# A change to a kernel

A Trainium2 kernel in Tile. Each change is traced through the code before it is run; then its result is given, and at the end why.

## The inputs

From the reference program:

~~~python
D_MODEL = 1024
BATCH = 1
SEQ = 512
DEPTH = 1
CHUNK = 64
N_META = 16
QBLK = 128
SB_HEADS = 8
SB_HEAD_DIM = D_MODEL // SB_HEADS
DF_HEADS = 8
DF_HEAD_DIM = D_MODEL // (2 * DF_HEADS)
SB_W = SB_HEADS * SB_HEAD_DIM
DF_QK_W = DF_HEADS * 2 * DF_HEAD_DIM
DF_V_W = DF_HEADS * 2 * DF_HEAD_DIM
IN_W = 3 * SB_W + 2 * DF_QK_W + DF_V_W
D_FF = -(-(8 * D_MODEL) // (3 * 256)) * 256
EPS = 1e-6
kernel_name = 'hybrid_stickbreak_diffattn_block'
_drawn_inputs = setup_inputs
def setup_inputs(seed: int = 0) -> dict:
    key = jax.random.key(seed)
    ks = jax.random.split(key, 20)
    f32 = jnp.float32
    nrm = lambda k, shape, scale: (jax.random.normal(k, shape, f32) * scale)
    gain = lambda k, shape: 1.0 + 0.05 * jax.random.normal(k, shape, f32)
    return {
        'x': jax.random.normal(ks[0], (BATCH, SEQ, D_MODEL), f32),
        'meta': nrm(ks[1], (N_META, D_MODEL), 1.0),
        'norm_mix_g': gain(ks[2], (DEPTH, D_MODEL)),
        'w_in': nrm(ks[3], (DEPTH, D_MODEL, IN_W), D_MODEL ** -0.5),
        'w_gate': nrm(ks[4], (DEPTH, D_MODEL, 2 * D_MODEL), D_MODEL ** -0.5),
        'b_gate': nrm(ks[5], (DEPTH, 2 * D_MODEL), 0.1),
        'lam_q1': nrm(ks[6], (DEPTH, DF_HEAD_DIM), 0.1),
        'lam_k1': nrm(ks[7], (DEPTH, DF_HEAD_DIM), 0.1),
        'lam_q2': nrm(ks[8], (DEPTH, DF_HEAD_DIM), 0.1),
        'lam_k2': nrm(ks[9], (DEPTH, DF_HEAD_DIM), 0.1),
        'subln_g': gain(ks[10], (DEPTH, 2 * DF_HEAD_DIM)),
        'w_br_sb': nrm(ks[11], (DEPTH, SB_W, D_MODEL), SB_W ** -0.5),
        'w_br_df': nrm(ks[12], (DEPTH, DF_V_W, D_MODEL), DF_V_W ** -0.5),
        'w_out': nrm(ks[13], (DEPTH, D_MODEL, D_MODEL), D_MODEL ** -0.5),
        'norm_ffn_g': gain(ks[14], (DEPTH, D_MODEL)),
        'w_ffn_gate': nrm(ks[15], (DEPTH, D_MODEL, D_FF), D_MODEL ** -0.5),
        'w_ffn_up': nrm(ks[16], (DEPTH, D_MODEL, D_FF), D_MODEL ** -0.5),
        'w_ffn_down': nrm(ks[17], (DEPTH, D_FF, D_MODEL), D_FF ** -0.5),
        'norm_final_g': gain(ks[18], (D_MODEL,)),
    }
def setup_inputs(seed=0):
    import zlib
    import numpy as np
    out = dict(_drawn_inputs(seed))
    spreads = {}
    factors = {'lam_q1': 172.336, 'lam_k2': 200.0, 'lam_k1': 8.0}
    for name, (base, spread) in spreads.items():
        noise = np.random.default_rng([zlib.crc32(name.encode()), seed]).standard_normal(out[name].shape)
        drawn = base * np.exp(spread * noise) if base else spread * noise
        out[name] = __import__('jax').numpy.asarray(drawn.astype(out[name].dtype))
    for name, factor in factors.items():
        out[name] = (out[name] * factor).astype(out[name].dtype)
    return out
~~~

## The kernel

This version passes the check below. Parts that the changes do not touch are left out, as marked.

~~~python
import math
from contextlib import ExitStack
import concourse.bass as bass
import concourse.tile as tile
from concourse import mybir
from concourse.masks import make_identity
from concourse._compat import with_exitstack
F32 = mybir.dt.float32
F32R = mybir.dt.float32r
BF16 = mybir.dt.bfloat16
AF = mybir.ActivationFunctionType
ALU = mybir.AluOpType
AX = mybir.AxisListType
P = 128
D = 1024
SEQ = 512
NM = 16
L = NM + SEQ
KT = D // P
# ... lines 20 to 22 left out
NQ = SEQ // P
DFF = 2816
NFF = DFF // P
# ... lines 26 to 36 left out
def block_kernel(ctx: ExitStack, tc: tile.TileContext, x, meta, norm_mix_g, w_in, w_gate, b_gate,
# ... lines 38 to 44 left out
    wpool = ctx.enter_context(tc.tile_pool(name="wpool", bufs=4))
    xtp = ctx.enter_context(tc.tile_pool(name="xtp", bufs=1))
    small = ctx.enter_context(tc.tile_pool(name="small", bufs=4))
    ps_z = ctx.enter_context(tc.tile_pool(name="ps_z", bufs=2, space=PSUM))
    ps_mm = ctx.enter_context(tc.tile_pool(name="ps_mm", bufs=4, space=PSUM))
    def mm_tile():
        return ps_mm.tile([P, 512], F32, tag="mm", name="mm")
    def tr_tile():
        return ps_mm.tile([P, 512], F32, tag="mm", name="tr")
# ... lines 54 to 60 left out
    def split(hi, lo, src, lo_eng=None, hi_copy=None, after=None):
        cast["last"] = (hi_copy or nc.scalar.copy)(hi, src)
# ... lines 63 to 69 left out
    def cols(key, view, c0):
        stream.append((key, view, c0, P, 0, KT))
    def rows(key, view, c0, k0):
        stream.append((key, view, c0, 512, k0, k0 + 2))
# ... lines 74 to 98 left out
    OUT = (("a11", "b11", 0), ("s1", "t1", 2), ("s2", "t2", 0), ("s4", "b22", 2), ("s3", "t3", 0), ("a12", "b21", 1),
           ("a22", "t4", 0))
    out_at = {"a11": (0, 0), "a12": (4, 0), "a21": (0, 512), "a22": (4, 512)}
    for w, _, _ in OUT:
        for k0 in (0, 2):
# ... lines 104 to 108 left out
    for f in range(NFF):
        cols(("fg", f), w_fg, f * P)
        cols(("fu", f), w_fu, f * P)
    NK = NFF // 2
    DK = range(0, NK, 2)
    w_sum = {(n, k0): sums_dram.tile([P, 2, 512], F32, name=f"d{n}_{k0}") for n in ("s1", "s2", "s3", "s4") for k0 in DK}
    raw_at = {"a11": (0, 0), "a12": (NK, 0), "a21": (0, 512), "a22": (NK, 512)}
    DOWN = (("a11", "b11", 0), ("a12", "b21", 1), ("s1", "t1", 2), ("s2", "t2", 0), ("s4", "b22", 2), ("s3", "t3", 0),
            ("a22", "t4", 0))
    for w, _, _ in DOWN:
        for k0 in DK:
            if w in raw_at:
                k, c0 = raw_at[w]
                stream.append((("down", w, k0), w_fd, c0, 512, k + k0, k + min(k0 + 2, NK)))
            else:
                stream.append((("down", w, k0), w_sum[w, k0], 0, 512, 0, min(2, NK - k0)))
# ... lines 125 to 128 left out
    def sum_jobs(raw, kept, ks):
        return [lambda to=to, of=of, k0=k0, i=i: summed_in(kept(to, k0), (raw if of[0] == "a" else kept)(of, k0), i > 3)
                for i, (to, of) in enumerate((("s1", "a21"), ("s2", "a11"), ("s3", "a21"), ("s4", "a12"),
                                              ("s1", "a22"), ("s3", "a11"), ("s2", "s1"), ("s4", "s2")))
# ... lines 133 to 154 left out
    def stage_one():
# ... lines 156 to 158 left out
        key, view, c0, cw, k0, k1 = stream[n]
# ... lines 160 to 172 left out
                st = wpool.tile([P, 1024 // cw, cw], F32, tag="wst", bufs=3, name="wst")[:, 0:k1 - k0]
            else:
                st = fpools["slots"][:, slot, 0:k1 - k0]
        staged.append(st)
# ... lines 177 to 183 left out
        k, _, _, cw, k0, k1 = stream[n]
        loaded[k] = tuple(wpool.tile([P, 1024 // cw, cw], F32R, tag=t, name=t)[:, 0:k1 - k0] for t in ("wh", "wl"))
        return loaded[k]
    def generic(n):
        wh, wl = parts(n)
        split(wh, wl, staged[n], nc.gpsimd if n < 3 else None, after="qy" if n == first_down else None)
# ... lines 190 to 192 left out
        return tuple(wpool.tile([P, KT, P], F32R, tag=t, name=t) for t in ("wh", "wl"))
    def c1(f, g, u, pool, bufs):
        wh, wl = chunk()
# ... lines 196 to 203 left out
        wh, wl = chunk()
# ... lines 205 to 207 left out
    def c3(f, g, u, pool, bufs):
        nc.vector.tensor_tensor(u[:, K1], g[:, K1], u[:, K1], op=ALU.add)
        wh, wl = chunk()
        split(wh, wl, u)
        ops[f, "s3"], ops[f, "a22"] = (wh[:, K1], wl[:, K1]), (wh[:, K2], wl[:, K2])
# ... lines 213 to 215 left out
        wh, wl = chunk()
# ... lines 217 to 219 left out
    for n in range(START, first_ffn):
# ... lines 221 to 224 left out
        for fn in fns:
            prep_at[key if fn is generic else (fn, key[0:2])] = len(prep)
            prep.append((fn, n if fn is generic else key[0:2]))
# ... lines 228 to 239 left out
        at = at_of[key]
# ... lines 241 to 253 left out
        (wh, wl), (ah, al) = w, act
        mm3(ps, [(wh[:, k], wl[:, k], ah[:, k, tok], al[:, k, tok]) for k in range(*ks)], ks[0] == 0, ks[1] == KT)
    def halves(key, act, tok, evac, by_token=False):
        cell = {}
        def piece(hf):
            if hf == 0:
                cell["ps"] = mm_tile()
            cs = slice(hf * 256, (hf + 1) * 256)
            proj(cell["ps"][:, cs], weights(key), act, slice(tok.start + cs.start, tok.start + cs.stop))
# ... lines 263 to 275 left out
    xtp.tile([P, 48], F32, name="pad_x")
    xT_h = xtp.tile([P, KT, XP], F32R, tag="xT_h", name="xT_h")
    xT_l = xtp.tile([P, KT, XP], F32R, tag="xT_l", name="xT_l")
# ... lines 279 to 282 left out
    y_part = {n: [ydram.tile([P, SEQ], F32, name=f"{n}_{f}") for f in range(KT)] for n in ("y_sb", "y_df")}
    mid = ExitStack()
    opool = mid.enter_context(tc.tile_pool(name="opool", bufs=2))
    def gate_tile(br):
        return opool.tile([P, XP], F32, tag=f"sg{br}", name="sg")[:, 0:SEQ]
# ... lines 288 to 312 left out
        nc.vector.tensor_scalar(v, ss, scale, EPS if more is None else more, op0=ALU.mult, op1=ALU.add)
# ... lines 314 to 328 left out
    ALL = slice(0, SEQ)
    att = ExitStack()
    ap_ = att.enter_context(tc.tile_pool(name="att", bufs=1))
# ... lines 332 to 346 left out
    def product(f, w, t, ps, start):
        (wh, wl), (th, tl) = ops[f, w], t
        mm3(ps, [(wh[:, k], wl[:, k], th[:, k], tl[:, k]) for k in range(4)], start, True, True)
    H1, H2 = slice(0, HL), slice(HL, L)
    xsum = {}
    def seven_units(f, vT, k_neg):
# ... lines 353 to 355 left out
        def run(w, t, i, start):
            prepare(prep_at[{"a": c1, "s": c2}[w[0]] if w in ("a11", "a12", "s1", "s2") else c4 if w == "s4" else c3, f] + READY)
            product(f, w, xsum[t], e[i], start)
        def u1():
# ... lines 360 to 363 left out
            with tc.high_priority(offset=EVAC):
                nc.scalar.copy(qq[0][:, 0], e[0])
                nc.vector.tensor_tensor(vT[:, H1], e[1], qq[0][:, 0], op=ALU.add)
        def u2():
            run("s2", "t2", 0, False)
            with tc.high_priority(offset=EVAC):
                nc.scalar.copy(qq[0][:, 1], e[0])
            run("s1", "t1", 2, True)
        def u3():
            run("s3", "t3", 0, False)
            with tc.high_priority(offset=EVAC):
                nc.scalar.copy(qq[1][:, 0], e[0])
                nc.vector.scalar_tensor_tensor(qq[1][:, 1], e[2], -1.0, qq[1][:, 0], op0=ALU.mult, op1=ALU.subtract)
                k_neg(qq[1][:, 1], H2, 1.0)
        def u4():
            run("a22", "t4", 0, False)
# ... lines 380 to 391 left out
    def sum_units():
# ... lines 393 to 395 left out
        for i, n in enumerate(("t1", "t2", "t3", "t4")):
# ... lines 397 to 399 left out
        def steps(ks):
            f = {n: opool.tile([P, 2, HL], F32, tag=f"sg{i % 2}", name="f_" + n) for i, n in enumerate(("t1", "t2", "t3", "t4"))}
# ... lines 402 to 416 left out
            def s2():
                whole("t4", "b21")
                nc.vector.tensor_tensor(f["t4"], f["t2"], f["t4"], op=sub)
                cut("t2", -1.0)
                for n in ("t1", "t3", "t4"):
# ... lines 422 to 424 left out
    def v_units(key, d):
        vT = d["vT"] = ap_.tile([P, L], F32, tag="vT", bufs=1, name="vT")
        def turn():
# ... lines 428 to 434 left out
            nc.scalar.copy(vh, pv[:, 0:3])
            nc.vector.tensor_tensor(vl, pv[:, 0:3], vh.bitcast(F32), op=ALU.subtract)
            nc.scalar.copy(vf[:, 0], pt[:, 3 * P:4 * P])
            nc.scalar.copy(v_s.rearrange("p (t q) -> p t q", q=32)[:, :, 32 - NM:32],
                           vT[:, NM:L].rearrange("p (t q) -> p t q", q=P)[:, :, P - NM:P])
            nc.tensor.transpose(p5[:, 0:P], v_s, ident)
            nc.scalar.copy(vf[:, 1], p5[:, 0:P])
            d["v"] = (vf, vh, vl)
        return kv_units(key, lambda ps, s: nc.scalar.copy(vT[:, s], ps)), turn
    def attn_out(blocks, d, lo_rows):
# ... lines 445 to 449 left out
        def turned():
# ... lines 451 to 456 left out
            for j, pt in enumerate(banks):
                n = 512 - j * P
                c = slice(off[j], off[j] + n)
                nc.scalar.copy(a_h[:, c], pt[:, 0:n])
                nc.vector.tensor_tensor(a_l[:, c], pt[:, 0:n], a_h[:, c].bitcast(F32), op=ALU.subtract)
            nc.scalar.copy(a_f, z1[:, 1, 0:P])
# ... lines 463 to 478 left out
    def sb_units(h):
        d = {}
        qh = ap_.tile([P, SEQ], F32R, tag="qh", name="qh")
        ql = ap_.tile([P, SEQ], F32R, tag="ql", name="ql")
# ... lines 483 to 494 left out
    def sb_head(h, d, o_h, o_l):
# ... lines 496 to 507 left out
        for z, n in ((zA, 416), (zB, HL)):
# ... lines 509 to 521 left out
            res.append(sf)
# ... lines 523 to 528 left out
        nc.scalar.copy(o_h, ps)
        nc.vector.tensor_tensor(o_l, ps, o_h.bitcast(F32), op=ALU.subtract)
    def df_units(h):
        d = {}
        hs = (slice(0, 64), slice(64, 128))
        if h % 2:
            both = opool.tile([P, 4 * L + 2 * SEQ], F32R, tag="y_df", name="dqk", bufs=1)
            q = [both[:, 4 * L + c * SEQ:4 * L + (c + 1) * SEQ] for c in range(2)]
            k = [both[:, 2 * c * L:2 * (c + 1) * L].rearrange("p (a l) -> p a l", a=2) for c in range(2)]
        else:
            q = [ap_.tile([P, SEQ], F32R, tag=("qh", "ql")[c], name=f"dq{c}") for c in range(2)]
# ... lines 540 to 558 left out
    def df_head(h, d, o_h, o_l):
# ... lines 560 to 614 left out
        of = ap_.tile([P, SEQ], F32, tag="of", name="of")
        sq = ap_.tile([P, SEQ], F32, tag="sq", name="sq")
        sqh = ap_.tile([P, SEQ], F32R, tag="a_h", name="sqh")
        sql = ap_.tile([P, SEQ], F32R, tag="a_l", name="sql")
        nc.scalar.copy(of, ps)
        eng = nc.gpsimd if h < NH - 1 else nc.vector
        eng.tensor_tensor(sq, of, of, op=ALU.mult)
        split(sqh, sql, sq, lo_eng=eng)
        def norm():
# ... lines 624 to 629 left out
            nc.vector.tensor_tensor(of, of, sq, op=ALU.mult)
            nc.scalar.activation(o_h, of, AF.Copy, scale=g_sub)
            nc.vector.scalar_tensor_tensor(o_l, of, g_sub, o_h.bitcast(F32), op0=ALU.mult, op1=ALU.subtract)
        late.append(norm)
    def y_units(name, i, o):
        def unit(fs):
            wh, wl = weights((name, i))
            for f in fs:
                ps = mm_tile()
                cs = slice(f % 4 * P, (f % 4 + 1) * P)
                mm3(ps, [(wh[:, k, cs], wl[:, k, cs], o[0][:, k], o[1][:, k]) for k in range(2)])
                if y_out:
                    ys = y_out[0][:, y_count[0] % KT]
                elif y_count[0] % 2:
                    ys = ap_.tile([P, SEQ], F32, tag="ys", bufs=2, name="ys")
# ... lines 645 to 647 left out
                nc.scalar.copy(ys, ps)
# ... lines 649 to 658 left out
    g_part = [ydram.tile([P, SEQ], F32, name=f"g_{br}") for br in range(2)]
# ... lines 660 to 700 left out
    def warm_up(n, to=ps_w, w=512):
        for i in range(n):
            nc.tensor.matmul(to[:, 0:w], lhsT=warm_w[i % 2], rhs=warm[:, 0:w], start=True, stop=True)
# ... lines 704 to 710 left out
    def squares(t, a, on_act):
        if a == 0:
            sums[t] = [small.tile([P, 1], F32, tag=f"ss{i}", name="ss", bufs=2) for i in range(2)]
        half, to = xs[:, t, a * 512:(a + 1) * 512], sums[t][a]
        if on_act:
            nc.scalar.activation(junk[0], half, AF.Square, accum_out=to)
        else:
            nc.vector.tensor_tensor_reduce(junk[1], half, half, scale=1.0, scalar=0.0, op0=ALU.mult, op1=ALU.add,
                                           accum_out=to)
        if a == 0:
            nc.vector.tensor_scalar(to, to, 1.0 / D, EPS, op0=ALU.mult, op1=ALU.add)
# ... lines 722 to 733 left out
    def evac_x(half, k):
        cs = slice(NM + half * 256, NM + (half + 1) * 256)
        p = tb[k % 4][:, k // 4 * 256:(k // 4 + 1) * 256]
        nc.scalar.activation(xT_h[:, k, cs], p, AF.Copy, scale=g_mix[:, k:k + 1])
        nc.vector.scalar_tensor_tensor(xT_l[:, k, cs], p, g_mix[:, k:k + 1], xT_h[:, k, cs].bitcast(F32),
# ... lines 739 to 741 left out
    def split_part(n, a, b, hi=nc.scalar.copy, lo=nc.gpsimd.tensor_tensor):
        wh, wl = loaded[stream[n][0]]
# ... lines 744 to 828 left out
    for br in range(2):
        name, head = (("y_sb", sb_head), ("y_df", df_head))[br]
        if br:
            nc.gpsimd.memset(a_s, 0.0)
            y_out.append(xtp.tile([P, KT, SEQ], F32, tag="y_sb", name="y_out"))
        for h in range(NH):
# ... lines 835 to 839 left out
            if h % 2 == 0:
                o = [opool.tile([P, 2, SEQ], F32R, tag=t, name=t) for t in ("o_h", "o_l")]
# ... lines 842 to 876 left out
    for sg in sg0 + sg1:
        behind(nc.scalar.activation(sg, sg, AF.Sigmoid), "norm")
    att.close()
    mgp = mid.enter_context(tc.tile_pool(name="mgp", bufs=1))
    mg_h = mgp.tile([P, KT, SEQ], F32R, name="mg_h")
    mg_l = mgp.tile([P, KT, SEQ], F32R, name="mg_l")
    def y_back(f):
        got = []
        for name in ("y_sb", "y_df"):
            y = mgp.tile([P, SEQ], F32, tag=name, name=name, bufs=2)
            nc.sync.dma_start(y, y_part[name][f])
            got.append(y)
        return got
    T1, T2 = slice(0, 256), slice(256, 512)
    tp_ctx = ExitStack()
    tp = tp_ctx.enter_context(tc.tile_pool(name="tp", bufs=1, side="right"))
    tsum = {n: tuple(tp.tile([P, 4, 256], F32R, name=f"{n}_{c}") for c in "hl") for n in ("t1", "t2", "t4")}
# ... lines 894 to 897 left out
    def cut(to, k, src, scale=1.0):
        th, tl = (v[:, k] for v in to)
# ... lines 900 to 902 left out
    def merge_sums(f, m):
        k = f % 4
        b11, b12 = mf[:, k, T2], mf[:, k, T1]
        if f < 4:
            split(mg_h[:, f, T2], mg_l[:, f, T2], b11)
            nc.vector.tensor_tensor(b11, b11, b12, op=sub)
            split(*(v[:, k] for v in tsum["t1"]), b11)
        else:
            b21, b22 = m[:, T2], m[:, T1]
            nc.vector.tensor_tensor(b11, b11, b22, op=add)
            cut(tsum["t2"], k, b11, -1.0)
            def rest():
                split(mg_h[:, f], mg_l[:, f], m)
                nc.vector.tensor_tensor(b12, b22, b12, op=sub)
                split(mg_h[:, k, T1], mg_l[:, k, T1], b12)
                nc.vector.tensor_tensor(b21, b11, b21, op=sub)
                split(*(v[:, k] for v in tsum["t4"]), b21)
            if f < KT - 1:
                rest()
            else:
                last_sums.append(rest)
    merge_order = [1, 2, 0, *range(3, KT)]
    ys = [y_back(f) for f in merge_order[:2]]
    for i, f in enumerate(merge_order):
        sg = (sg0, sg1)[i] if i < 2 else [gate_tile(br) for br in range(2)]
        if i + 2 < KT:
            ys.append(y_back(merge_order[i + 2]))
        for br, y in enumerate(ys[i]):
            if f == 0:
                nc.sync.dma_start(sg[br], g_part[br])
                nc.scalar.activation(sg[br], sg[br], AF.Sigmoid)
            elif f > 2:
                for u in gate(br, f, sg[br], AF.Sigmoid):
                    u()
            gated = nc.vector.tensor_tensor(sg[br], sg[br], y, op=ALU.mult)
# ... lines 938 to 941 left out
        m = mf[:, f] if f < 4 else sg[0]
        merged = nc.vector.tensor_tensor(m, sg[0], sg[1], op=ALU.add)
# ... lines 944 to 951 left out
    hT_h, hT_l = (xtp.tile([P, KT, SEQ], F32R, tag=t, name=n)
                  for t, n in (("xT_h", "hT_h"), ("xT_l", "hT_l")))
    hT = (hT_h, hT_l)
    otok = dict(tsum, b11=tuple(v[:, K1, T2] for v in (mg_h, mg_l)), t3=tuple(v[:, K1, T1] for v in (mg_h, mg_l)),
                b21=tuple(v[:, K2, T2] for v in (mg_h, mg_l)), b22=tuple(v[:, K2, T1] for v in (mg_h, mg_l)))
    tsum = dict(tsum)
    tsum["t3"] = tuple(v[:, K1, T2] for v in hT)
    for n, k, t in (("b11", K1, T1), ("b21", K2, T1), ("b22", K2, T2)):
        tsum[n] = tuple(v[:, k, t] for v in hT)
# ... lines 961 to 965 left out
    def turned(tp_):
        cs = slice(tp_ * 256, (tp_ + 1) * 256)
        banks = [z_tile() for _ in range(2)]
        for k in range(0, KT, 2):
# ... lines 970 to 974 left out
            for i in range(2):
                g = g_ffn[:, k + i:k + i + 1]
                p = pt[:, i * 256:(i + 1) * 256]
                nc.scalar.activation(hT_h[:, k + i, cs], p, AF.Copy, scale=g)
                nc.vector.scalar_tensor_tensor(hT_l[:, k + i, cs], p, g, hT_h[:, k + i, cs].bitcast(F32),
# ... lines 980 to 985 left out
                x, y = (bf[0][0], bf[0][1]) if k < 4 else (bf[0][1], bf[1][1])
                cast["bf"] = nc.vector.scalar_tensor_tensor(y[:, k % 4], p, g_ffn[:, k:k + 1], x[:, k % 4], op0=ALU.mult, op1=ALU.subtract)
    def block_sums():
        (b11, b12), (b21, b22) = bf
        sub, add = ALU.subtract, ALU.add
        for n, v in (("t1", b12), ("t2", b22)):
            th, tl = tsum[n]
            nc.scalar.activation(th, v, AF.Copy, scale=-1.0)
            nc.vector.scalar_tensor_tensor(tl, v, -1.0, th.bitcast(F32), op0=ALU.mult, op1=sub)
        nc.vector.tensor_tensor(b11, b22, b11, op=sub)
        nc.vector.tensor_tensor(b21, b22, b21, op=sub)
        for n, v in (("t3", b11), ("t4", b21)):
            split(*tsum[n], v)
    def done(t):
        normed(t)
        if t == 2:
            turned(0)
    e1 = [mm_tile() for _ in range(2)]
    acc = [[mm_tile() for _ in range(2)], e1, [z_tile()[:, 0] for _ in range(2)]]
    def out_steps(i, t):
        w, b, e = OUT[i]
        ah, al = otok[b]
        q = slice(t * P, (t + 1) * P)
        for k in range(4):
            wh, wl = weights(("out", w, k // 2 * 2))
            mm3(acc[e][t], [(ah[:, k, q], al[:, k, q], wh[:, k % 2], wl[:, k % 2])],
                k == 0 and w in ("a11", "s1", "a12"), k == 3, True)
    def to_out(t, half, ps, op, last=False):
        cs = slice(half * 512, (half + 1) * 512)
        with tc.high_priority(offset=EVAC):
            nc.vector.tensor_tensor(hres[:, t, cs], hres[:, t, cs], ps, op=op)
        if last:
            sq = mgp.tile([P, 512], F32, tag="y_sb", bufs=2, name="sq")
            s0, s1 = ssq[t][:, 0:1], ssq[t][:, 1:2]
            nc.scalar.activation(sq, hres[:, t, cs], AF.Square, accum_out=(s1 if half else s0))
            if half == 0:
                nc.vector.tensor_scalar(s0, s0, 1.0 / D, EPS, op0=ALU.mult, op1=ALU.add)
            else:
                done(t)
    for i in range(5):
        for t in range(2):
            out_steps(i, t)
            if (i, t) == (1, 0):
                prepare(prep_at["out", "s2", 2])
                last_sums.pop()()
            ps = acc[OUT[i][2]][t]
            if i == 0:
                to_out(2 + t, 0, ps, add)
            elif i == 1:
                to_out(t, 1, ps, sub)
            elif i == 2:
                to_out(t, 0, ps, add)
            elif i == 3:
                to_out(t, 0, ps, add, True)
            else:
                to_out(t, 1, ps, sub, True)
    for t in range(2):
        out_steps(5, t)
        to_out(2 + t, 0, acc[1][t], add, True)
        out_steps(6, t)
        to_out(2 + t, 1, acc[0][t], sub, True)
    early = [mm_tile() for _ in range(4)]
    plain = [(n, f) for f in range(2) for n in ("fg", "fu")]
    def early_products(blocks, tok):
        for i in blocks:
            proj(early[i][:, tok], weights(plain[i]), hT, tok)
    early_products((0, 1), T1)
    bank = {}
    def rows_of(f):
        return f, staged[at_of["fg", f]], staged[at_of["fu", f]] if len(staged) > at_of["fu", f] else None, fpools.get("w"), 2
    def first(f):
        bank[f] = [mm_tile()[:, 0:256], mm_tile()[:, 0:256]]
        product(f, "a11", tsum["b11"], bank[f][0], True)
        product(f, "a12", tsum["b21"], bank[f][1], True)
    turned(1)
    early_products((2, 3), T1)
    early_products(range(4), T2)
    stage(at_of["fg", 2] + 1)
    block_sums()
    c1(*rows_of(2))
    use_table("silu_and_others")
    mid.close()
    with tc.tile_pool(name="ffn", bufs=1) as fp:
        aT = fp.tile([P, NFF, SEQ], F32, name="aT")
        gF = fp.tile([P, D], F32, name="gF")
        nc.gpsimd.dma_start(gF, norm_final_g.rearrange("(o d) -> o d", o=1).broadcast_to([P, D]))
# ... lines 1072 to 1077 stand in the diff
        jobs += [(generic, n) for n in range(first_down, len(stream))]
        made = {"n": 0}
        def ready(upto):
            for fn, f in jobs[made["n"]:upto]:
                if fn is not generic:
                    stage(at_of["fu", f] + 1)
                else:
                    stage(f + 3)
                fn(*((f,) if fn is generic else rows_of(f)))
                if fn is c4:
                    stage(at_of["fu", f] + 6)
            made["n"] = max(made["n"], upto)
        def at_job(fn, f):
            return jobs.index((fn, f))
        def quarter(name, bufs=2):
            return fw.tile([P, 256], F32, tag=name, bufs=bufs, name=name)
        def first_out(f):
            e1, e2 = bank[f]
            sg = fw.tile([P, SEQ], F32, tag="sg", bufs=2, name="sg")
            bank[f] = e1, e2, z_tile()[:, 0, 0:256], sg
            with tc.high_priority(offset=EVAC):
                q1 = quarter("q1")
                nc.scalar.copy(q1, e1)
                nc.vector.tensor_tensor(sg[:, T1], e2, q1, op=ALU.add)
            nc.scalar.activation(sg[:, T1], sg[:, T1], AF.Silu)
        def second(f):
            e1, e2, e3, sg = bank[f]
            qx, qy = quarter("qx"), quarter("qy")
            product(f, "s2", tsum["t2"], e1, False)
            with tc.high_priority(offset=EVAC):
                cast["qx"] = nc.scalar.copy(qx, e1)
            ready(at_job(c3, f) + 2)
            product(f, "s1", tsum["t1"], e3, True)
            product(f, "s3", tsum["t3"], e1, False)
            with tc.high_priority(offset=EVAC):
                cast["qy"] = nc.scalar.copy(qy, e1)
                nc.vector.tensor_tensor(qy, e3, qy, op=ALU.add)
            return qx, qy
# ... lines 1116 to 1122 stand in the diff
                product(f, "s4", tsum["b22"], e3, False)
                with tc.high_priority(offset=EVAC):
                    nc.vector.tensor_tensor(sg[:, T2], e3, qx, op=ALU.add)
                nc.scalar.activation(sg[:, T2], sg[:, T2], AF.Silu)
                nc.vector.scalar_tensor_tensor(aT[:, f, T2], qy, -1.0, sg[:, T2], op0=ALU.mult, op1=ALU.mult)
            for half in (up, gate_and_up) if f < NFF - 1 else (gate_and_up, up):
                half()
        for f in range(2):
            sg = fw.tile([P, SEQ], F32, tag="sg", bufs=2, name="sg")
            nc.scalar.activation(sg, early[2 * f], AF.Silu)
            nc.vector.tensor_tensor(aT[:, f], early[2 * f + 1], sg, op=ALU.mult)
        with tc.high_priority(offset=EVAC):
            ready(1)
        first(2)
        first_out(2)
        dw, acts = None, []
        order_of = [(w, b, e, k0) for w, b, e in DOWN for k0 in DK]
        pair = {"b11": (0, T1), "b21": (NK, T1), "b22": (NK, T2), "t1": (0, T1), "t3": (0, T2), "t4": (NK, T1)}
        part = {}
        def block(b, k0):
            n = min(2, NK - k0)
            if b == "t2":
                return part["t2"][:, k0:k0 + n]
            k, cs = pair[b]
            return aT[:, k + k0:k + k0 + n, cs]
        def act_parts(upto):
            for i in range(len(acts), min(len(order_of), upto)):
                _, b, _, k0 = order_of[i]
                n = min(2, NK - k0)
                pool, tag, bufs = ((dw, "da", 4), (fw, ("wsu", "s21")[i % 2], 2))[i % 8 < 4]
                a = pool.tile([P, 2, 2, 256], F32R, tag=tag, bufs=bufs, name="da")
                src, sign = block(b, k0), -1.0 if b == "t2" else 1.0
                part_h = nc.scalar.activation(a[:, 0, 0:n], src, AF.Copy, scale=sign)
                if i < 2:
                    behind(part_h, "qx")
                nc.vector.scalar_tensor_tensor(a[:, 1, 0:n], src, sign, a[:, 0, 0:n].bitcast(F32), op0=ALU.mult, op1=ALU.subtract)
                acts.append(a)
        def token_sum(name, k0):
            b11, b12, b21, b22 = block("t1", k0), block("t3", k0), block("b21", k0), block("b22", k0)
            to, x, y, op = {"t1": (b11, b11, b12, ALU.subtract), "t2": (block("t2", k0), b11, b22, ALU.add),
                            "t3": (b12, b22, b12, ALU.subtract), "t4": (b21, block("t2", k0), b21, ALU.subtract)}[name]
            nc.vector.tensor_tensor(to, x, y, op=op)
# ... lines 1165 to 1170 stand in the diff
                first_out(f + 1)
            if f == NFF - 1:
                act_parts(3)
            third(f, *rest)
            if f == NFF - 1:
                use_table(LN_EXP)
            ready(at_job(c4, f) + 2)
            tick(1, 1)
        assert not background
        tp_ctx.close()
        dw = inner.enter_context(tc.tile_pool(name="dw", bufs=1, reuse_waits="tile"))
        def down_weights(key):
            ready(jobs.index((generic, at_of[key])) + READY)
            stage(at_of[key] + READY + 6)
            return loaded[key]
        fpools["down"] = down_weights
        fpools["slots"] = xtp.tile([P, NM + KT * SEQ], F32, tag="xT_l", name="slots")[:, NM:].rearrange(
            "p (a b c) -> p a b c", a=4, b=2)
        part["t2"] = xtp.tile([P, NM + KT * SEQ], F32, tag="xT_h", name="t2f")[:, NM:NM + NK * 256].rearrange(
            "p (k t) -> p k t", t=256)
        ov = out[0].rearrange("(t p) d -> p t d", p=P)
        def finish(t):
            r = rstd(ssq[t][:, 1:2], more=ssq[t][:, 0:1])()
            o = outs[t]
            nc.vector.tensor_scalar(o[:, 0:512], o[:, 0:512], r, None, op0=ALU.mult)
            nc.sync.dma_start(ov[:, t, 0:512], o[:, 0:512])
            nc.scalar.activation(o[:, 512:D], o[:, 512:D], AF.Copy, scale=r)
            nc.sync.dma_start(ov[:, t, 512:D], o[:, 512:D])
        outs = {}
        ssq = [small.tile([P, 2], F32, tag=f"ssq{t}", bufs=2, name="ssq") for t in range(NQ)]
        D1, D2 = slice(0, 512), slice(512, D)
        def to_res(t, cs, ps, op):
            nc.vector.tensor_tensor(hres[:, t, cs], hres[:, t, cs], ps, op=op)
        def summed(t, cs):
            sq = dw.tile([P, 512], F32, tag="y_sb", bufs=2, name="sq")[:, 0:cs.stop - cs.start]
            s0, s1 = ssq[t][:, 0:1], ssq[t][:, 1:2]
            nc.scalar.activation(sq, hres[:, t, cs], AF.Square, accum_out=(s1 if cs.start else s0))
            if cs.start == 0:
                nc.vector.tensor_scalar(s0, s0, 1.0 / D, EPS, op0=ALU.mult, op1=ALU.add)
            elif cs.stop < D:
                nc.vector.scalar_tensor_tensor(s0, s1, 1.0 / D, s0, op0=ALU.mult, op1=ALU.add)
        def gained(t, cs):
            if t not in outs:
                outs[t] = dw.tile([P, D], F32, tag="outs", name="outs", bufs=2)
                nc.gpsimd.tensor_tensor(outs[t][:, D1], hres[:, t, D1], gF[:, D1], op=ALU.mult)
            nc.gpsimd.tensor_tensor(outs[t][:, cs], hres[:, t, cs], gF[:, cs], op=ALU.mult)
        zt = [z_tile() for _ in range(2)]
        acc = [[z[:, 0] for z in zt], [mm_tile(), mm_tile()], [z[:, 1] for z in zt]]
        extra = mm_tile()
        add, sub = ALU.add, ALU.subtract
        todo = [(n, k0) for n in ("t1", "t2", "t3", "t4") for k0 in DK]
        def step(i, j, t, c0=0, c1=512, start=False, stop=False):
            w, b, e, k0 = order_of[i]
            act_parts(i + 3)
            wh, wl = weights(("down", w, k0))
            a, q = acts[i], slice(t * P, (t + 1) * P)
            ps = extra if c0 else acc[e][t]
            mm3(ps[:, c0:c1], [(a[:, 0, j, q], a[:, 1, j, q], wh[:, j, c0:c1], wl[:, j, c0:c1])], start, stop, True)
        fresh = {0: 0, 1: 1, 2: 2}
        for ph, (w, b, e) in enumerate(DOWN):
            i0 = ph * len(DK)
            steps = [(i0 + k // 2, k % 2) for k in range(NK)]
            tail = 6 if ph == 6 else 3
            first_k = (lambda k: k == 0) if fresh[e] == ph else (lambda k: False)
            for k in range(0, NK - tail, 2):
                i = i0 + k // 2
                while todo and len(todo) > 24 - i / 1.55:
                    token_sum(*todo.pop(0))
                for t in range(2):
                    for j in range(min(2, NK - tail - k)):
                        if ph == 6 and t:
                            step(i, j, t, 0, 256)
                            step(i, j, t, 256, 512, start=k + j == 0)
                        else:
                            step(i, j, t, start=first_k(k + j))
            for t in range(2):
                for c0, c1 in ((0, 256), (256, 512)) if ph == 6 and t else ((0, 512),):
                    for k, (i, j) in enumerate(steps[NK - tail:]):
                        if t == 0 and j == 0:
                            while todo and len(todo) > 24 - i / 1.55:
# ... lines 1251 to 1253 left out
                    cs = slice(512 + c0, 512 + c1)
# ... lines 1255 to 1273 left out
                    elif w == "a22":
                        to_res(t, cs, ps[:, c0:c1], sub)
                        summed(t, cs)
                        gained(t, cs)
# ... lines 1278 to 1282 left out
_OUTS = [((1, SEQ, D), 'float32')]
def kernel(**inputs):
# ... lines 1285 to 1291 left out
    for name in _INS:
        a = _np.ascontiguousarray(inputs[name])
        arrays[f"in_{name}_dram"] = a
        args.append(nc.dram_tensor(f"in_{name}_dram", a.shape, _mybir.dt.from_np(a.dtype), kind="ExternalInput").ap())
    for i, (shape, dtype) in enumerate(_OUTS):
        dt = _mybir.dt.from_np(_np.dtype(dtype))
        args.append(nc.dram_tensor(f"out_{i}_dram", shape, dt, kind="ExternalOutput").ap())
# ... lines 1299 to 1303 left out
~~~

## The check

Each version is built for the chip and then run in the instruction-level simulator with its race detector on. The run must end, and the outputs must be finite and agree with the reference within bounds. A version can fail by a data race, a semaphore race, a deadlock, NaN or inf, wrong values, a read of memory that it has not written, or a refusal by the build. The simulator fills memory that was never written with NaN and refuses most reads of bytes that still belong to an earlier tile. Tile gives a tile its slot at its first write; tiles of one tag take their slots in the order in which the code first writes them, while other ready work may be reordered; a deadlock over slots is found when the kernel is built.

## Change 1, to the kernel above

~~~diff
--- before.py
+++ after.py
@@ -1072,6 +1072,11 @@
         inner = ExitStack()
         fw = inner.enter_context(tc.tile_pool(name="ffw", bufs=1))
         fpools["w"] = fw
+        t4_copy = []
+        def copy_t4():
+            for v in tsum["t4"]:
+                t4_copy.append(fw.tile([P, 4, 256], F32R, name="t4_copy"))
+                nc.scalar.copy(t4_copy[-1], v.bitcast(F32))
         jobs = []
         for f in range(2, NFF):
             jobs += [(c2, f), (c3, f)] + [(c1, f + 1)] * (f + 1 < NFF) + [(c4, f)]
@@ -1116,7 +1121,7 @@
         def third(f, qx, qy):
             e1, e2, e3, sg = bank[f]
             def up():
-                product(f, "a22", tsum["t4"], e1, False)
+                product(f, "a22", t4_copy if f % 4 == 3 else tsum["t4"], e1, False)
                 with tc.high_priority(offset=EVAC):
                     nc.vector.scalar_tensor_tensor(aT[:, f, T1], e1, -1.0, sg[:, T1], op0=ALU.mult, op1=ALU.mult)
             def gate_and_up():
@@ -1165,6 +1170,8 @@
         for f in range(2, NFF):
             ready(at_job(c2, f) + 3)
             rest = second(f)
+            if f == 2:
+                copy_t4()
             if f < NFF - 1:
                 ready(at_job(c1, f + 1) + 2)
                 first(f + 1)
~~~

### Trace

1. The diff, hunk by hunk.
   - Hunk 1 adds the list `t4_copy` and the function `copy_t4`. For each of the two parts of `tsum["t4"]` it takes `fw.tile([P, 4, 256], F32R, name="t4_copy")` and fills it with one ScalarE copy. Pool `fw` has `bufs=1`, and neither a `tag` nor a `bufs` is passed.
   - Hunk 2 makes `up()` in `third` read `t4_copy` when `f % 4 == 3`, otherwise `tsum["t4"]`.
   - Hunk 3 calls `copy_t4()` once, at `f == 2`, after `second(2)`.

2. Is the list filled before it is read? The loop is `for f in range(2, NFF)` with NFF = 2816 / 128 = 22. At f = 2 the call runs, and `third(2)` takes `tsum["t4"]` since 2 % 4 = 2. The readers are f = 3, 7, 11, 15 and 19. At f = 3 the list already holds two tiles, and `(wh, wl), (th, tl) = ops[f, w], t` unpacks a two-element list as it does a tuple. At f = 21, 21 % 4 = 1, so the original is read. The code order closes this.

3. Who writes the source? `tsum = dict(tsum)` keeps "t4" from pool `tp`, and `block_sums()` writes it with `split(*tsum[n], v)` before the loop. `tp_ctx.close()` comes after the loop. The copy reads those written bytes while the pool is open.

4. Operand legality: source and destination are `[P, 4, 256]` in SBUF, and the source goes through `bitcast(F32)`, with F32R as output. ScalarE can read and write SBUF. Re-rounding values already held as F32R should leave them unchanged, so values raise no concern. The matmul slices `th[:, k]` are 256 wide, the same as before.

5. Space: each tile is 4 * 256 * 4 = 4096 bytes per partition. The `fw` tiles made in omitted lines are not visible, so the total cannot be formed.

6. How many slots do the two copies have? Both come from one call site in a loop, with the one name "t4_copy" and no tag. By default such loop tiles share a tag, and a tag has `bufs` slots. Here `bufs=1`, so there is one slot of 4096 bytes for two tiles. By contrast, the originals are made with `name=f"{n}_{c}"`, a separate name for the high and low part. Nothing in hunk 1 gives the second tile its own slot.

7. Does the sharing lead to an overwrite or to a wait? A tile's slot is released only after all of its accessors. Call the tiles H (first) and Lo (second). H is first written by the first `nc.scalar.copy`. Lo's first write is the second copy, which needs the slot and therefore H's release. H is read by the "a22" products of f = 3, 7, 11, 15 and 19, so its release waits for the last matmul of f = 19 that reads `th`.

8. Can f = 19 be reached without Lo? At f = 3, `product` runs `mm3(ps, [(wh[:, k], wl[:, k], th[:, k], tl[:, k]) for k in range(4)], start, True, True)`. The body of `mm3` is left out, but `tl` is passed as the low part of the activation, and a three-product split reads it. Those matmuls accumulate into `e1` of f = 3 and need Lo written.
   - Lo's copy waits for H's release, which waits for f = 19.
   - f = 19's `e1` comes from `mm_tile()`, tag "mm", four slots. `first(f)` takes two per f, so f = 5 already needs the banks of f = 3.
   - Those banks are released only after f = 3's last product into `e1` and its evacuation into `aT[:, 3, T1]`, which need Lo.

   The cycle is: copy of Lo → release of H → a22 at f = 19 → bank rotation → a22 at f = 3 → copy of Lo.

9. Could reordering of ready work break it? Tiles of one tag are first written in code order, so H precedes Lo, and f = 5's banks follow f = 3's. Even f = 3 alone is stuck: its release of H belongs to the same tile lifetime that extends to f = 19. No schedule satisfies all the edges.

10. Remaining place: the copies sit on ScalarE between the `qy` evacuation and `first_out(3)`. That placement is harmless for data, since the `tsum["t4"]` reads by PE and ScalarE are both reads.

11. Weighing: the one fault is the single slot shared by two tiles that must both be live from f = 3 to f = 19. It holds on every schedule and is met while the kernel is built, before any value is computed. A stale read is not expected, because the slot is not handed over early. The forecast is a deadlock over the `t4_copy` slot, with a space refusal as the small alternative that step 5 leaves open.

Verdict before the run: it deadlocks (chance of passing: 4 in 100).

### Result

The version deadlocked.

~~~text
DeadlockException: Deadlock detected!
Tile slots_9670 (needed by I-9681, InstDMACopy from kernel.py::178) is waiting for a slot of tag 'xT_l' of pool 'xtp' (bufs=1); all of that tag's slots are held by hT_l_6465.
Tile t4_copy_7219 (needed by I-7220, InstTensorCopy from kernel.py::1079) is waiting for a slot of tag 't4_copy' (without tag= or offset=, a tile's tag is its name) of pool 'ffw' (bufs=1); all of that tag's slots are held by t4_copy_7217.
Tile sg_7893 (needed by I-7897, InstTensorTensor from kernel.py::1106) is waiting for a slot of tag 'sg' (without tag= or offset=, a tile's tag is its name) of pool 'ffw' (bufs=2); all of that tag's slots are held by sg_7258, sg_7766.
Tile wsu_8116 (needed by I-8117, InstDMACopy from kernel.py::178) is waiting for a slot of tag 'wsu' (without tag= or offset=, a tile's tag is its name) of pool 'ffw' (bufs=2); all of that tag's slots are held by wsu_7863, wsu_7990.
Tile mm_7994 (needed by I-7996, InstMatmult from kernel.py::250) is waiting for a slot of tag 'mm' (without tag= or offset=, a tile's tag is its name) of pool 'ps_mm' (bufs=4); all of that tag's slots are held by mm_7232, mm_7740, mm_7867, mm_7868.
Tile wst_8118 (needed by I-8119, InstDMACopy from kernel.py::178) is waiting for a slot of tag 'wst' (without tag= or offset=, a tile's tag is its name) of pool 'wpool' (bufs=3); all of that tag's slots are held by wst_7738, wst_7865, wst_7992.
Tile wh_8062 (needed by I-8064, InstTensorCopy from kernel.py::62) is waiting for a slot of tag 'wh' (without tag= or offset=, a tile's tag is its name) of pool 'wpool' (bufs=4); all of that tag's slots are held by wh_7301, wh_7809, wh_7940, wh_8057.
If the tiles on a line above must be live at the same time, raise bufs= for their tag or give some of them another tag.
  line 1306, in kernel: with _tile.TileContext(nc) as tc:
~~~

## Why change 1 failed

Another version passed the same check. Against the failing version (the hunks that bear on the fault; one other is left out):

~~~diff
--- before.py
+++ after.py
@@ -1066,17 +1066,20 @@
     use_table("silu_and_others")
     mid.close()
     with tc.tile_pool(name="ffn", bufs=1) as fp:
-        aT = fp.tile([P, NFF, SEQ], F32, name="aT")
+        CUT = 17
+        aT = [fp.tile([P, CUT, SEQ], F32, name="aT")]
+        t4_copy = fp.tile([P, NFF - CUT, SEQ], F32R, tag="aT_end", name="t4_copy").rearrange(
+            "p a (b t) -> p (a b) t", t=256)
+        t4_copy = t4_copy[:, 0:4], t4_copy[:, 4:8]
+        def ff(a, b, cs=ALL):
+            if b > CUT and len(aT) == 1:
+                aT.append(fp.tile([P, NFF - CUT, SEQ], F32, tag="aT_end", name="aT_end"))
+            return aT[0][:, a:b, cs] if b <= CUT else aT[1][:, a - CUT:b - CUT, cs]
         gF = fp.tile([P, D], F32, name="gF")
         nc.gpsimd.dma_start(gF, norm_final_g.rearrange("(o d) -> o d", o=1).broadcast_to([P, D]))
         inner = ExitStack()
         fw = inner.enter_context(tc.tile_pool(name="ffw", bufs=1))
         fpools["w"] = fw
-        t4_copy = []
-        def copy_t4():
-            for v in tsum["t4"]:
-                t4_copy.append(fw.tile([P, 4, 256], F32R, name="t4_copy"))
-                nc.scalar.copy(t4_copy[-1], v.bitcast(F32))
         jobs = []
         for f in range(2, NFF):
             jobs += [(c2, f), (c3, f)] + [(c1, f + 1)] * (f + 1 < NFF) + [(c4, f)]
@@ -1121,21 +1124,21 @@
         def third(f, qx, qy):
             e1, e2, e3, sg = bank[f]
             def up():
-                product(f, "a22", t4_copy if f % 4 == 3 else tsum["t4"], e1, False)
+                product(f, "a22", t4_copy if f in (3, 7, 11, 15) else tsum["t4"], e1, False)
                 with tc.high_priority(offset=EVAC):
-                    nc.vector.scalar_tensor_tensor(aT[:, f, T1], e1, -1.0, sg[:, T1], op0=ALU.mult, op1=ALU.mult)
+                    nc.vector.scalar_tensor_tensor(ff(f, f + 1, T1)[:, 0], e1, -1.0, sg[:, T1], op0=ALU.mult, op1=ALU.mult)
             def gate_and_up():
                 product(f, "s4", tsum["b22"], e3, False)
                 with tc.high_priority(offset=EVAC):
                     nc.vector.tensor_tensor(sg[:, T2], e3, qx, op=ALU.add)
                 nc.scalar.activation(sg[:, T2], sg[:, T2], AF.Silu)
-                nc.vector.scalar_tensor_tensor(aT[:, f, T2], qy, -1.0, sg[:, T2], op0=ALU.mult, op1=ALU.mult)
+                nc.vector.scalar_tensor_tensor(ff(f, f + 1, T2)[:, 0], qy, -1.0, sg[:, T2], op0=ALU.mult, op1=ALU.mult)
             for half in (up, gate_and_up) if f < NFF - 1 else (gate_and_up, up):
                 half()
         for f in range(2):
             sg = fw.tile([P, SEQ], F32, tag="sg", bufs=2, name="sg")
             nc.scalar.activation(sg, early[2 * f], AF.Silu)
-            nc.vector.tensor_tensor(aT[:, f], early[2 * f + 1], sg, op=ALU.mult)
+            nc.vector.tensor_tensor(ff(f, f + 1)[:, 0], early[2 * f + 1], sg, op=ALU.mult)
         with tc.high_priority(offset=EVAC):
             ready(1)
         first(2)
@@ -1171,7 +1174,8 @@
             ready(at_job(c2, f) + 3)
             rest = second(f)
             if f == 2:
-                copy_t4()
+                for to, of in zip(t4_copy, tsum["t4"]):
+                    nc.scalar.copy(to, of.bitcast(F32))
             if f < NFF - 1:
                 ready(at_job(c1, f + 1) + 2)
                 first(f + 1)
~~~

`copy_t4()` runs `t4_copy.append(fw.tile([P, 4, 256], F32R, name="t4_copy"))` twice. No tag is passed, so, as the message says, the tag is the name, and pool `ffw` has `bufs=1`: one slot for two tiles that must live together.

The high part, t4_copy_7217, holds the slot until its last reader, the "a22" product of f = 19. The low part, t4_copy_7219, cannot be written until then. But f = 3 also reads the low part, so its "a22" stops and never frees its bank or `sg`; f = 7 stops the same way. The listed ids fit this: sg_7258 and sg_7766 differ by 508, as mm_7232 and mm_7740 do, four steps of the 127 between mm_7740, mm_7867 and mm_7994. Likely these are f = 3 and f = 7, with f = 8 waiting for `sg` (sg_7893) while holding mm_7867 and mm_7868, and f = 9 waiting for mm_7994. So f = 19 is never reached.

The repair cures it: both parts become `t4_copy[:, 0:4], t4_copy[:, 4:8]` of one tile, so one slot suffices. That tile shares tag "aT_end" with the tail of `aT`, first written at f = 17, and the reader list `f in (3, 7, 11, 15)` ends before that.

The deciding rule is in the message and the code: one slot per tag here, held until the tile's last accessor.

On a chip. The build stops while the instructions are being ordered, so no program exists and nothing reaches a chip.

The trace in hindsight. The forecast was right. Steps 6 and 7 decided it: one slot, two tiles, and a first tile held to f = 19.

Step 8 is false in "so f = 5 already needs the banks of f = 3", and in having both of those banks wait for f = 3's last product into `e1`. `first_out` releases the second bank of each f early, and f = 4, 5 and 6 read `tsum["t4"]`, so they can finish in the other banks. By the ids, the `mm` wait likely comes at f = 9, behind f = 3, 7 and 8, and the two `sg` slots matter too. The conclusion survives.

Step 8 also rested on the left-out body of `mm3`, and says so. Step 5 formed no space total; the message names slots.

To carry over. When a change makes tiles in a loop under one name in a pool with `bufs=1`, and several must be live at once, compare their number with the slots of that tag. Then follow the first tile's last reader to see whether it depends on the second tile.
